# Two-layer conditioned encoder with gated feed-forward, two attentions and pooling

A Trainium2 kernel in Tile, and a series of changes to it. Each change is traced through the code, then its result is given.

Each of two layers runs a gated feed-forward block, a mixer of two attentions and four windowed poolings, and a second feed-forward block, with modulation vectors computed on the side. FP32 operands are split into a high and a low FP32R part, and `triple` multiplies them in three TensorE passes into the PSUM tags `acc` and `mm`; `wide` and `seven` replace eight block products by seven. A counter `pe` of TensorE work paces deferred tasks: `later` queues one and `poll`, called in every `triple`, traces it when due. SBUF tiles share slots by tag (17 for `b`, two for `strip`, one for `ssum`), and intermediates pass through `x_dram`, `u_dram` and `th_dram`. The framework derives every semaphore wait from the traced reads and writes and hands out the slots of a tag in the order of first writes.

## The inputs

The reference program's inputs, by name, type and shape:

~~~text
x: float32 [1, 512, 1024]
c: float32 [1, 1024]
w_ada: float32 [2, 1024, 9216]
b_ada: float32 [2, 9216]
norm_gain: float32 [2, 3, 1024]
ffn_w_gate: float32 [2, 2, 1024, 2816]
ffn_w_up: float32 [2, 2, 1024, 2816]
ffn_w_down: float32 [2, 2, 2816, 1024]
w_in: float32 [2, 1024, 6664]
qk_gain: float32 [2, 4, 64]
rel_bias: float32 [2, 8, 257]
forget_bias: float32 [2, 8]
w_pool: float32 [2, 4, 128, 128]
pool_scale: float32 [2, 512]
w_branch: float32 [2, 3, 512, 1024]
w_out: float32 [2, 1024, 1024]
~~~

## The kernel

This version passes the check below. Parts that the changes do not touch are left out, as marked.

~~~python
import contextlib
import numpy as np
import concourse.bass as bass
import concourse.tile as tile
from concourse import mybir
from concourse.masks import make_identity
F32 = mybir.dt.float32
F32R = mybir.dt.float32r
I32 = mybir.dt.int32
AF = mybir.ActivationFunctionType
ALU = mybir.AluOpType
AX = mybir.AxisListType
P = 128
T = 512
D = 1024
KD = D // P
FF = 2816
KF = FF // P
L = 2
H = 8
HD = 64
NT = T // P
EPS = 1e-6
NEG = -1e30
BIG = 3.0e38
WINDOWS = (2, 4, 8, 16)
FVOFF = (0, 128, 384, 768)
FVLEN = 1280
def encoder_kernel(tc, xT, c, w_ada, b_ada, gains, w_gate, w_up, w_down, w_qkv, w_f, w_ubg,
# ... lines 30 to 32 left out
    def open_pool(**kw):
        p = tc.tile_pool(**kw)
        pools.append(p)
        return p.__enter__()
# ... lines 37 to 42 left out
    NB, NRAW = 17, 2
    def nm(s):
        uid[0] += 1
        return f"{s}_{uid[0]}"
    def st(shape, dt, tag, bufs):
        return sb.tile(shape, dt, tag=tag, bufs=bufs, name=nm(tag))
    def acc(shape=(P, T)):
        return ps.tile(list(shape), F32, tag="acc", bufs=4, name=nm("acc"))
    def mmt(shape=(P, T)):
        return ps.tile(list(shape), F32, tag="mm", bufs=4, name=nm("mm"))
    def blk(tag, dt=F32R):
        bufs = {"xv": 4, "v2": 4, "b": NB}[tag]
        return st([P, 2, T], dt, tag, bufs)
    def t1(cols=T):
        return st([P, cols], F32, "t1", 2)
    def t2(cols=T):
        return st([P, cols], F32, "t2", 3)
# ... lines 60 to 62 left out
    class Task:
        def __init__(self, due, fn, group=None):
            self.due, self.fn, self.group = due, fn, group
        def run(self):
            fn, self.fn = self.fn, None
            if fn is not None:
                fn()
    def later(delay, fn, group=None):
        t = Task(pe[0] + delay, fn, group)
        tasks.append(t)
        return t
    def poll(everything=False, group=None):
        if polling[0]:
            return
        polling[0] = True
        while True:
            ready = [t for t in tasks if t.fn is None or everything or t.due <= pe[0]
                     or (group is not None and t.group == group)]
            if not ready:
                break
            t = min(ready, key=lambda z: z.due)
            tasks.remove(t)
            t.run()
        polling[0] = False
    def triple(o, lh, ll, rh, rl, start, stop):
        poll()
        mm(o, lh, rh, start=start, stop=False)
        mm(o, lh, rl, start=False, stop=False)
        mm(o, ll, rh, start=False, stop=stop)
        pe[0] += 3.0 * max(o.shape[-1], 256) / T
# ... lines 93 to 99 left out
    ident = cp.tile([P, P], F32, name="ident")
    make_identity(nc, ident)
    ones = cp.tile([P, P], F32, name="ones")
    nc.vector.memset(ones, 1.0)
    silc = [st([P, D], F32, "b", NB)]
    sil_dram = dr.tile([1, D], F32, name="sil_dram")
# ... lines 106 to 123 left out
    badac = cp.tile([P, L, 9, KD], F32, name="badac")
    nc.sync.dma_start(badac, b_ada)
    gainc = cp.tile([P, L, 3, KD], F32, name="gainc")
    nc.sync.dma_start(gainc, gains)
    qkgc = cp.tile([P, L, 4], F32, name="qkgc")
    psc = cp.tile([P, L, 4], F32, name="psc")
    fbc = cp.tile([H, L], F32, name="fbc")
    icnt = cp.tile([P, 4, 16], F32, name="icnt")
    cmask = cp.tile([P, P], F32, name="cmask")
    nc.gpsimd.memset(cmask, 0.0)
    nc.gpsimd.affine_select(cmask, cmask, pattern=[[-1, P]], base=0, channel_multiplier=1,
                            compare_op=ALU.is_ge, fill=NEG)
    qg8 = cp.tile([P, L, 4], F32, name="qg8")
    def late_inputs():
        for tile_, src in ((qkgc, qk_gain), (psc, pool_scale), (fbc, fbias), (icnt, inv_cnt)):
            nc.sync.dma_start(tile_, src)
        nc.sync.dma_start(sil_dram, crow)
        nc.vector.tensor_scalar(qg8, qkgc, HD ** -0.5, None, op0=ALU.mult)
    hhi = cp.tile([P, KD, T], F32R, name="hhi")
    hlo = cp.tile([P, KD, T], F32R, name="hlo")
    x_dram = dr.tile([4, P, 2 * T], F32, name="x_dram")
    fv_dram = [dr.tile([H, FVLEN], F32, name=f"fv_dram{l}") for l in range(L)]
    th_dram = [dr.tile([3, 4, P, 2 * T], F32, name=f"th_dram{l}") for l in range(L)]
    u_dram = [dr.tile([4, P, T], F32, name=f"u_dram{l}") for l in range(L)]
    last = {}
    @contextlib.contextmanager
    def after(what):
        if what in last:
            with tc.issue_after(last[what]):
                yield
        else:
            yield
    modc = cp.tile([P, L, 9, KD], F32, name="modc")
    apre = cp.tile([P, L, 3, KD], F32, name="apre")
    def mod_step(l, j, d, tag="raw"):
        raw = st([P, D], F32, tag, {"v2": 4, "raw": NRAW, "b": NB}[tag])
        with after("dma"):
            nc.sync.dma_start(raw, w_ada[l, j, d])
        m = modc[:, l, j, d:d + 1]
        with after("norm"):
            dot = nc.vector.tensor_tensor_reduce(out=raw, in0=raw, in1=silc[0], scale=1.0,
                                                 scalar=badac[:, l, j, d:d + 1], op0=ALU.mult, op1=ALU.add,
                                                 accum_out=m).ins
# ... lines 167 to 180 left out
    def mod_pop():
        if mod_ptr[0] < len(mod_queue):
            mod_step(*mod_queue[mod_ptr[0]], mod_tag[0])
            mod_ptr[0] += 1
    def mod_need(l, j):
        while mod_ptr[0] < min(len(mod_queue), (l * 9 + j + 1) * 8 - 16):
            mod_pop()
    MOD_RATE = [1.0]
# ... lines 189 to 198 left out
    def side_work(side=True):
# ... lines 200 to 203 left out
        elif side and in_ffn[0] and mod_tag[0] != "raw":
            mod_credit[0] += MOD_RATE[0]
            while mod_credit[0] >= 1.0:
                mod_credit[0] -= 1.0
                mod_pop()
    def wchunk(src, shape, side=True, spare=None, lo_eng=None, keep=False):
        lo_eng = lo_eng or nc.vector
        side_work(side)
        raw = st([P] + list(shape), F32, *(("b", NB) if spare else ("raw", NRAW)))
        last["dma"] = nc.sync.dma_start(raw, src).ins
        if spare == "ptb":
            both = st([P, 2] + list(shape), F32R, "ptb", 2)
            hi, lo = both[:, 0], both[:, 1]
        elif spare == "b":
            hi = st([P] + list(shape), F32R, "b", NB)
            lo = st([P] + list(shape), F32R, "b", NB)
        else:
            hi = st([P] + list(shape), F32R, "whi", 3)
            lo = st([P] + list(shape), F32R, "wlo", 3)
        with behind("scalar"):
            nc.scalar.copy(hi, raw)
        with behind("vector"):
            lo_eng.tensor_tensor(lo, raw, hi.bitcast(F32), op=ALU.subtract)
        return (hi, lo, raw) if keep else (hi, lo)
# ... lines 228 to 241 left out
    def rsqrt(v, n):
        return list(rsqrt_steps(v, n))[-1]
    def xd(d):
        return x_blocks[d // 2][:, d % 2, :]
    HALF = T // 2
    class Norm:
# ... lines 248 to 254 left out
        def sq(self, d, hs):
# ... lines 256 to 271 left out
            nc.scalar.activation(self.xa[d // 2][:, d % 2, cols], x, AF.Identity, scale=apre[:, self.l, self.s, d:d + 1])
        def front(self, hs, bank):
            if self.state[hs] > 0:
                return
            self.state[hs] = 1
            w = self.work[hs]
            pv = bank((P, 2))
            for t in range(2):
                mm(pv[:, t:t + 1], w[:, t * P:(t + 1) * P], ones[:, 0:1], start=True, stop=True)
            v = st([P, 2], F32, "nt_v", 2)
            nc.vector.tensor_scalar(v, pv, 1.0 / D, EPS, op0=ALU.mult, op1=ALU.add)
            r = rsqrt(v, 2)
            for t in range(2):
                nc.vector.tensor_scalar(w[:, HALF + t * P:HALF + (t + 1) * P], ident, r[:, t:t + 1], None, op0=ALU.mult)
        def back(self, hs, bank):
            self.back_start(hs, bank)
            while self.pieces[hs]:
                self.pieces[hs].pop(0)()
        def back_start(self, hs, bank):
            if self.state[hs] > 1:
                return
# ... lines 293 to 309 left out
            for d in range(KD):
                later(STEP * d, lambda d=d: self.pieces[hs].pop(0)() if len(self.pieces[hs]) == KD - d else None)
    def split_to(hi, lo, src):
        nc.scalar.copy(hi, src)
        nc.vector.tensor_tensor(lo, src, hi.bitcast(F32), op=ALU.subtract)
# ... lines 315 to 361 left out
    STEP = 3
    T_FIRST, T_STEP = 40, 16
    FIRST, SECOND = slice(0, HALF), slice(HALF, T)
    def minus(o, a, b):
        nc.vector.tensor_tensor(o, a, b, op=ALU.subtract)
    class Blocks:
        def __init__(self, xa=None, bias=None):
# ... lines 369 to 372 left out
            self.todo = [lambda fn=fn, i=i + m: fn(i) for steps in (one, two) for m in range(2) for fn, i in steps]
        def schedule(self, start, step):
            count = len(self.todo)
            for i in range(count):
                later(start + step * i, lambda i=i: self.todo.pop(0)() if len(self.todo) == count - i else None)
        def finish(self):
            while self.todo:
                self.todo.pop(0)()
# ... lines 381 to 398 left out
        def split(self, q):
            self.parts[q] = blk("b"), blk("b")
            split_to(*self.parts[q], self.full[q])
        def operand(self, name):
# ... lines 403 to 407 left out
            return [tuple(part[:, k % 2, cols] for part in self.parts[q0 + k // 2]) for k in range(4)]
    def seven(srcs, blocks, bank):
        raws = []
        for src in srcs:
# ... lines 412 to 458 left out
    class Ffn:
        def __init__(self, l, s):
            self.l, self.s, self.ms = l, s, 2 * s
            self.norm = None
        def gate_up(self, which, n, **kw):
            return wchunk((w_gate, w_up)[which][self.l, self.s, n], (KD, P), **kw)
        def prefetch(self, xtag):
            mod_need(self.l, 3 * self.ms + 1)
            self.norm = Norm(self.l, self.ms, xtag)
        def prefetch_weights(self):
            self.pre = [self.gate_up(0, 0, spare="ptb"), self.gate_up(1, 0, spare="ptb"), self.gate_up(0, 1, spare="b")]
        def unit(self, o, w, cols=slice(0, T), ks=range(KD)):
            for k in ks:
                triple(o[:, cols], w[0][:, k, :], w[1][:, k, :], hhi[:, k, cols], hlo[:, k, cols],
                       k == 0, k == KD - 1)
        def act(self, n, pg, pu, sg=None):
            if sg is None:
                sg = apply([pg], AF.Silu)
            pr = t2(T)
            parts = pu if isinstance(pu, list) else [pu]
            m = T // len(parts)
            for i, p in enumerate(parts):
                cols = slice(i * m, (i + 1) * m)
                nc.vector.tensor_tensor(pr[:, cols], p, sg[:, cols], op=ALU.mult)
            a = blk("b")
            split_to(a[:, 0, :], a[:, 1, :], pr)
            return a
        def run(self, nxt):
# ... lines 487 to 490 left out
            for part, (f0, nf) in enumerate(parts):
# ... lines 492 to 519 left out
                elif part == 1:
                    blocks.finish()
                MOD_RATE[0] = 0.0 if part else 1.0
                while part and n < nf:
                    both = [apply(p, AF.Silu)
                            for p in seven([w_gate[l, s, f0 + n + i] for i in range(2)], blocks, acc)]
                    ups = seven([w_up[l, s, f0 + n + i] for i in range(2)], blocks, mmt)
                    for i, sg in enumerate(both):
                        acts.append(self.act(n + i, None, ups[i], sg))
                    n += 2
                while n < nf:
                    g = self.gate_up(0, f0 + n)
                    u = self.gate_up(1, f0 + n)
                    pg, pu = mmt(), mmt()
                    self.unit(pg, g)
                    self.unit(pu, u)
                    acts.append(self.act(n, pg, pu))
                    n += 1
                mod_need(l, 3 * ms + 2)
                MOD_RATE[0] = 1.9 if l == 0 and s == 0 else 1.2
                for c0 in (0, T):
                    def src(c):
                        r0 = (f0 + 2 * c) * P
                        return w_down[l, s, r0:r0 + 2 * P, c0:c0 + T].rearrange("(k p) c -> p k c", p=P)
                    def ops(hi, lo, kt, j):
                        return (hi[:, j * P:(j + 1) * P], lo[:, j * P:(j + 1) * P],
                                acts[kt][:, 0, :], acts[kt][:, 1, :])
                    last = part == len(parts) - 1
                    if last and c0 == 0 and nxt is not None:
                        nxt.prefetch("v2")
                        mod_tag[0] = "raw"
                    split = last and c0 > 0
                    hook = None
                    if split:
                        hook = nxt.prefetch_weights if nxt is not None else (lambda: None)
                    for j, hs, o in k_outer(src, nf // 2, ops, hook):
                        d = c0 // P + j
                        residual_tail(d, hs, o, modc[:, l, 3 * ms + 2, d:d + 1], nxt if last else None)
                        if last and nxt is None:
                            cols = slice(0, T) if hs is None else slice(hs * HALF, (hs + 1) * HALF)
                            nc.sync.dma_start(out[:, d, cols], xd(d)[:, cols])
        def start(self):
# ... lines 562 to 588 left out
            def h(d):
# ... lines 590 to 596 left out
                if d + 1 < KD:
                    with tc.issue_after(ready[0]):
                        mod_step(l, 0, d + 1, "v2")
                    with tc.issue_after(scaled):
                        ready[0] = mod_step(l, 1, d + 1, "v2")
            def product(d, w):
                for n in range(3):
                    for which in range(2):
                        i = 3 * which + n
                        triple(pgs[n][which], w[0][:, i, :], w[1][:, i, :], hhi[:, d, :], hlo[:, d, :],
                               d == 0, d == KD - 1)
# ... lines 608 to 615 left out
    def qkv_chunk(l, col, c, **kw):
        return wchunk(w_qkv[l, 2 * c * P:(2 * c + 2) * P, col * T:(col + 1) * T]
                      .rearrange("(k p) c -> p k c", p=P), (2, T), **kw)
    def proj(l, col, evac):
        accs = [acc() for _ in range(NT)]
        def three(t, k, hi, lo):
            tk = slice(t * P, (t + 1) * P)
            triple(accs[t], hhi[:, k, tk], hlo[:, k, tk], hi, lo, k == 0, k == KD - 1)
# ... lines 624 to 637 left out
        def __init__(self, tag, res):
            self.tag, self.res, self.sums = tag, res, None
            res.extend([None] * NT)
# ... lines 641 to 650 left out
        def begin(self):
            pass
    class Keys:
# ... lines 654 to 667 left out
        def evac(self, t, a):
            nc.scalar.copy(self.sum_tile()[:, t, :], a)
            self.done(t, a)
        def begin(self):
            qn, ss, gcol, is_q = self.sums, self.ss, self.gcol, self.is_q
            norm_of = {}
            def first():
                v = st([P, NT * H], F32, "nt_v32", 2)
                nc.vector.tensor_scalar(v, ss.rearrange("p t h -> p (t h)"), 1.0 / HD, EPS,
                                        op0=ALU.mult, op1=ALU.add)
                norm_of["steps"] = rsqrt_steps(v, NT * H)
                next(norm_of["steps"])
            def step():
                norm_of["r"] = next(norm_of["steps"])
            def scale(t):
                q3 = qn[:, t, :].rearrange("p (h d) -> p h d", h=H)
                r = norm_of["r"][:, t * H:(t + 1) * H].unsqueeze(2).to_broadcast([P, H, HD])
                nc.vector.tensor_tensor(q3, q3, r, op=ALU.mult)
            def turn(p):
                pt = mmt()
                for t in range(NT):
                    nc.tensor.transpose(pt[:, t * P:(t + 1) * P], qn[:, t, p * P:(p + 1) * P], ident)
                pe[0] += 2.2
                b = blk("b")
                if is_q:
                    self.lows.append(blk("b"))
                lows = self.lows
                first, second = slice(0, HD), slice(HD, P)
                for odd, (own, other) in enumerate(((first, second), (second, first))):
                    dst = b[:, odd, :]
                    gc = gcol[own, :]
                    nc.scalar.activation(dst[own, :], pt[own, :], AF.Identity, scale=gc)
                    low = dst[other, :]
                    if is_q:
                        nc.scalar.activation(low, pt[own, :], AF.Identity, scale=gc)
                        nc.gpsimd.memset(lows[p][other, odd, :].bitcast(F32), 0.0)
                        low = lows[p][own, odd, :]
                    nc.vector.scalar_tensor_tensor(low, pt[own, :], gc, dst[own, :].bitcast(F32),
                                                   op0=ALU.mult, op1=ALU.subtract)
                self.res.append((b, lows[p]) if is_q else b)
            todo = [first, step, step, step] + [lambda t=t: scale(t) for t in range(NT)]
            todo += [lambda p=p: turn(p) for p in range(4)]
            turns.append(todo)
            for n in range(8):
                later(PACE * n, lambda n=n: todo.pop(0)() if len(todo) == 12 - n else None)
            def ready(p):
                if len(todo) >= 4 - p:
                    if heads[0] < (Q_GATE if is_q else K_GATE)[p]:
                        later(8, lambda: ready(p))
                    else:
                        while len(todo) >= 4 - p:
                            todo.pop(0)()
            for p in range(4):
                later(TURN + 12 * p, lambda p=p: ready(p))
    def proj_qk(l, col, keys):
        yield from proj(l, col, keys.evac)
        keys.begin()
    def split_chunk(raw):
        hi, lo = st([P, 2, T], F32R, "whi", 3), st([P, 2, T], F32R, "wlo", 3)
        with behind("scalar"):
            nc.scalar.copy(hi, raw)
        with behind("vector"):
            nc.vector.tensor_tensor(lo, raw, hi.bitcast(F32), op=ALU.subtract)
        return hi, lo
    def qkv_raw(l, col, kh, c, tag):
        side_work()
        raw = st([P, 2, T], F32, tag, {"b": NB, "raw": NRAW}[tag])
        r0 = (4 * kh + 2 * c) * P
        src = w_qkv[l, r0:r0 + 2 * P, col * T:(col + 1) * T].rearrange("(k p) c -> p k c", p=P)
        last["dma"] = nc.sync.dma_start(raw, src).ins
        return raw
    def wide(l, cols, outs, blocks, order, pre=None):
        first, second = outs
        banks = {}
        kept = {"a21": [], "s1": []}
        two = (0, 1)
        def bank(name):
            if name not in banks:
                banks[name] = [(mmt if name == "y" else acc)() for _ in two]
            return banks[name]
        def product(name, left, right, start):
            o = bank(name)
            for c in two:
                hi, lo = left(c)
                pairs = [(t, kk) for t in two for kk in two]
                for n, (t, kk) in enumerate(pairs + pairs):
                    bh, bl = blocks.operand(right)[2 * c + kk]
                    tk = slice(t * P, (t + 1) * P)
                    poll()
                    if n < 4:
                        mm(o[t], bh[:, tk], hi[:, kk, :], start=start and c == 0 and kk == 0, stop=False,
                           skip_group_check=True)
                        mm(o[t], bl[:, tk], hi[:, kk, :], start=False, stop=False, skip_group_check=True)
                        pe[0] += 2.0
                    else:
                        mm(o[t], bh[:, tk], lo[:, kk, :], start=False, stop=c == 1 and kk == 1,
                           skip_group_check=True)
                        pe[0] += 1.0
        def copy_out(name, out, t0, done=False):
            for t in two:
                nc.scalar.copy(out.sum_tile()[:, t0 + t, :], banks[name][t])
                if done:
                    out.done(t0 + t)
        def add_out(name, out, t0):
            for t in two:
                s = out.sum_tile()[:, t0 + t, :]
                nc.vector.tensor_tensor(s, banks[name][t], s, op=ALU.add)
                out.done(t0 + t)
        def p1():
            if pre is None:
                kept["a11"] = [qkv_raw(l, cols[0], 0, c, "b") for c in two]
                product("x", lambda c: split_chunk(kept["a11"][c]), "B11", True)
            else:
                kept["a11"] = [p[2] for p in pre[:2]]
                product("x", lambda c: pre[c][:2], "B11", True)
            copy_out("x", first, 0)
        def p2():
            def left(c):
                if pre is not None:
                    return kept["a12"][c]
                raw = qkv_raw(l, cols[0], 1, c, "raw")
                parts = split_chunk(raw)
                if "s2" in kept:
                    minus(kept["s2"][c], raw, kept["s2"][c])
                    kept["s4"] = kept["s2"]
                return parts
            product("y", left, "B21", True)
            add_out("y", first, 0)
        def left5(c):
                if "ready" in kept and c == 0:
                    return kept["ready"]
                a21 = qkv_raw(l, cols[1], 0, c, "b")
                a22 = qkv_raw(l, cols[1], 1, c, "raw")
                s1 = st([P, 2, T], F32, "b", NB)
                nc.vector.tensor_tensor(s1, a21, a22, op=ALU.add)
                kept["a21"].append(a21)
                kept["s1"].append(s1)
                return split_chunk(s1)
        def prep5():
            kept["ready"] = left5(0)
        def p5():
            product("w", left5, "T1", True)
            copy_out("w", second, 2)
        def p6():
            kept["s2"] = kept["s1"]
            def left(c):
                minus(kept["s2"][c], kept["s1"][c], kept["a11"][c])
                return split_chunk(kept["s2"][c])
            product("x", left, "T2", False)
            copy_out("x", first, 2)
        def p7():
            def left(c):
                minus(kept["a11"][c], kept["a11"][c], kept["a21"][c])
                return split_chunk(kept["a11"][c])
            product("x", left, "T3", False)
            add_out("x", second, 2)
        def p3():
            def left(c):
                if "s4" in kept:
                    return split_chunk(kept["s4"][c])
                raw = qkv_raw(l, cols[0], 1, c, "raw")
                minus(kept["s2"][c], raw, kept["s2"][c])
                return split_chunk(kept["s2"][c])
            product("w", left, "B22", False)
            add_out("w", first, 2)
        def p4():
            product("x", lambda c: split_chunk(qkv_raw(l, cols[1], 1, c, "raw")), "T4", False)
            copy_out("x", second, 0, True)
        steps = {"P1": p1, "P2": p2, "P3": p3, "P4": p4, "P5": p5, "P6": p6, "P7": p7}
        if pre is not None:
            kept["a12"] = [pre[2][:2], split_chunk(qkv_raw(l, cols[0], 1, 1, "raw"))]
        for step in order:
            if callable(step):
                step(prep5)
            else:
                steps[step]()
        first.begin()
        second.begin()
    turns = []
    heads = [H]
    TURN = 52
    PACE = 5
    Q_GATE, K_GATE = (2, 2, 4, 4), (6, 6, 8, 8)
    def finish_turns(upto=3):
        for todo in turns:
            while len(todo) >= 4 - upto:
                todo.pop(0)()
    def forget(l):
        raw = st([P, KD, H], F32, "wf", 1)
        nc.sync.dma_start(raw, w_f[l])
        f2 = st([P, KD, 40], F32R, "ssum", 1)
        nc.gpsimd.memset(f2.bitcast(F32), 0.0)
        split_to(f2[:, :, :H], f2[:, :, 32:32 + H], raw)
        pf = mmt()
        for k in range(KD):
            poll()
            mm(pf[:40, :], f2[:, k, :], hhi[:, k, :], start=(k == 0), stop=False)
            mm(pf[:40, :], f2[:, k, :], hlo[:, k, :], start=False, stop=(k == KD - 1))
            pe[0] += 2.0
        z = t1(T)[:H, :]
        nc.scalar.copy(z, pf[32:32 + H, :])
        nc.vector.scalar_tensor_tensor(z, pf[:H, :], fbc[:, l:l + 1], z, op0=ALU.add, op1=ALU.add)
        a = t2(T)[:H, :]
        nc.vector.scalar_tensor_tensor(a, z, -1.0, z, op0=ALU.mult, op1=ALU.min)
        nc.scalar.activation(a, a, AF.Exp)
        nc.vector.tensor_scalar(a, a, 1.0, None, op0=ALU.add)
        nc.scalar.activation(a, a, AF.Ln)
        nc.vector.scalar_tensor_tensor(z, z, 0.0, a, op0=ALU.min, op1=ALU.subtract)
        cum = t2(T)[:H, :]
        nc.vector.tensor_tensor_scan(cum, z, z, 0.0, op0=ALU.add, op1=ALU.bypass)
        fv = st([H, 768], F32, "strip", 2)
        fz = st([H, T], F32, "ssum", 1)
        for i in range(NT):
            n = (i + 1) * P
            o = fv[:, FVOFF[i]:FVOFF[i] + n] if i < 3 else fz
            nc.vector.tensor_scalar(o, cum[:, :n], -1.0, cum[:, i * P:i * P + 1], op0=ALU.mult, op1=ALU.add)
        nc.sync.dma_start(fv_dram[l][:, :768], fv)
        nc.sync.dma_start(fv_dram[l][:, 768:], fz)
        yield
    def strip_a(l, h):
        s = st([P, 768], F32, "strip", 2)
        nc.sync.dma_start(s[:, :T], rel[l, h])
        nc.gpsimd.memset(s[0:64, T - 64:T], NEG)
        return [s[:, T - (i + 1) * P:T] for i in range(NT)]
    def strip_c(l, h):
        s = st([P, 768], F32, "strip", 2)
        nc.sync.dma_start(s, fv_dram[l][h:h + 1, :768].broadcast_to([P, 768]))
        z = st([P, T], F32, "ssum", 1)
        nc.sync.dma_start(z, fv_dram[l][h:h + 1, 768:].broadcast_to([P, T]))
        r = [s[:, FVOFF[i]:FVOFF[i] + (i + 1) * P] for i in range(3)] + [z]
        for i in range(NT):
            dg = r[i][:, i * P:(i + 1) * P]
            nc.gpsimd.tensor_tensor(dg, dg, cmask, op=ALU.add)
        return r
    def attention(qs, ks, vs, strip, ys, filler, budget, group, hooks={}):
        open_pt = {}
        def logits(h, i, strips):
            p, off = divmod(h, 2)
            (q, ql), k = qs[p], ks[p]
            odd = h % 2
            n = (i + 1) * P
            s = mmt()
            mm(s[:, :n], q[:, odd, i * P:(i + 1) * P], k[:, odd, :n], start=True, stop=False)
            mm(s[:, :n], ql[:, odd, i * P:(i + 1) * P], k[:, odd, :n], start=False, stop=True)
            lg = t1(T)[:, :n]
            mx = st([P, 1], F32, "mx", 4)
            nc.vector.tensor_tensor_reduce(out=lg, in0=s[:, :n], in1=strips[i], scale=-1.0, scalar=BIG,
                                           op0=ALU.add, op1=ALU.min, accum_out=mx)
            pr = t2(T)[:, :n]
            sm = st([P, 1], F32, "sm", 4)
            nc.scalar.activation(pr, lg, AF.Exp, bias=mx, scale=-1.0, accum_out=sm)
            rs = st([P, 1], F32, "rs", 4)
            nc.vector.reciprocal(rs, sm)
            eng = nc.vector if i == NT - 1 else nc.gpsimd
            eng.tensor_scalar(pr, pr, rs, None, op0=ALU.mult)
            pe[0] += 0.5 * (i + 1.5)
            later(LAG_T, lambda: turn(h, i, pr), group)
# ... lines 925 to 941 left out
        def weigh(h, half, pt):
            p, off = divmod(h, 2)
            rows = slice(off * HD, off * HD + HD)
            other = slice(HD - off * HD, 2 * HD - off * HD)
            if off == 0 and half == 0:
                ys.append(blk("b"))
            y = ys[p]
            o = mmt((P, HALF))
            nj = 2 * half + 2
            for j in range(nj):
                q0 = P if j == nj - 1 else 0
                v2 = vs[j][:, h, :, :].rearrange("p a d -> p (a d)")
                mm(o[:, q0:], v2, pt[:, 0, j, q0:], start=(j == 0), stop=False)
                mm(o[:, q0:], v2, pt[:, 1, j, q0:], start=False, stop=(j == nj - 1))
            cols = slice(half * HALF, (half + 1) * HALF)
            yl = t1(T)[:, :HALF]
            nc.scalar.copy(yl[rows, :], o[other, :])
            nc.vector.tensor_tensor(yl[rows, :], o[rows, :], yl[rows, :], op=ALU.add)
            nc.scalar.copy(y[rows, 0, cols], yl[rows, :])
            nc.gpsimd.tensor_tensor(y[rows, 1, cols], yl[rows, :], y[rows, 0, cols].bitcast(F32), op=ALU.subtract)
            pe[0] += 1.0 * nj
        for h in range(H):
            strips = strip(h)
            if h in hooks:
                hooks[h]()
            if group == "c":
                finish_turns(h // 2)
            for i in range(NT):
                logits(h, i, strips)
                if i == NT - 1:
                    heads[0] = h + 1
                poll()
                goal = pe[0] + budget
                while filler is not None and pe[0] < goal:
                    if next(filler, "end") == "end":
                        filler = None
                poll()
        if filler is not None:
            for _ in filler:
                pass
    LAG_T, LAG_V = 30, 14
    def inputs(l, i, bank, w=None):
        hi, lo = w or wchunk(w_ubg[l, i], (KD, P))
        o = bank()
        for k in range(KD):
            triple(o, hi[:, k, :], lo[:, k, :], hhi[:, k, :], hlo[:, k, :], k == 0, k == KD - 1)
            yield
        return o
    def pool_in(l, g, bank, w=None):
        pu = yield from inputs(l, g, bank, w)
        u = t1(T)
        nc.scalar.copy(u, pu)
        nc.sync.dma_start(u_dram[l][g], u)
    def gate_in(l, n, d, bank, dest=None):
        pg = yield from inputs(l, 4 + n * KD + d, bank)
        th = t1(T) if dest is None else dest
        nc.scalar.activation(th, pg, AF.Tanh, scale=0.5)
        if dest is None:
            nc.sync.dma_start(th_dram[l][n, d // 2, :, (d % 2) * T:(d % 2 + 1) * T], th)
    def gate_pair(l, n, q, tag):
        g = blk(tag, F32)
        nc.sync.dma_start(g, th_dram[l][n, q].rearrange("p (a t) -> p a t", a=2))
        return g
    def pool_front(l, g):
        w = WINDOWS[g]
        u = st([P, T + 16], F32, "b", NB)
        nc.gpsimd.memset(u[:, :16], 0.0)
        nc.sync.dma_start(u[:, 16:], u_dram[l][g])
        cur = u
        step = 1
        while step < w:
            nx = st([P, T + 16], F32, "strip", 2)
            nc.gpsimd.memset(nx[:, :16], 0.0)
            nc.vector.tensor_tensor(nx[:, 16:], cur[:, 16:], cur[:, 16 - step:T + 16 - step], op=ALU.add)
            cur = nx
            step *= 2
        hd = st([P, 16], F32, "hd", 1)
        nc.vector.tensor_tensor(hd, cur[:, 16:32], icnt[:, g, :], op=ALU.mult)
        df = st([P, T], F32, "ssum", 1)
        nc.vector.scalar_tensor_tensor(df[:, 16:], cur[:, 32:], 1.0 / w, u[:, 32:], op0=ALU.mult, op1=ALU.subtract)
        nc.vector.tensor_tensor(df[:, :16], hd, u[:, 16:32], op=ALU.subtract)
        b = blk("b")
        split_to(b[:, 0, :], b[:, 1, :], df)
        return b
    def pool_back(l, g, b, wp, ys):
        py = acc()
        triple(py, wp[0][:, g, :], wp[1][:, g, :], b[:, 0, :], b[:, 1, :], True, True)
        y = blk("b")
        sc = psc[:, l, g:g + 1]
        nc.scalar.activation(y[:, 0, :], py, AF.Identity, scale=sc)
        nc.vector.scalar_tensor_tensor(y[:, 1, :], py, sc, y[:, 0, :].bitcast(F32), op0=ALU.mult, op1=ALU.subtract)
        ys.append(y)
    def wpool_load(l):
        raw = st([P, 4, P], F32, "t1", 2)
        nc.sync.dma_start(raw, w_pool[l].rearrange("g c e -> c g e"))
        w = st([P, 2, 4, P], F32R, "pta", 1)
        split_to(w[:, 0], w[:, 1], raw)
        return w[:, 0], w[:, 1]
    def merge_units(l, n, ys, put, gates):
        wb = None
        for d in range(KD):
            if d % 2 == 0:
                wb = wchunk(w_branch[l, n, d:d + 2].rearrange("a p k c -> p a k c"), (2, 4, P))
            th = yield from gates(d)
            bh, bl = wb
            pb = acc()
            if n == 0 and d == 0:
                poll(group="a")
            for k in range(4):
                triple(pb, bh[:, d % 2, k, :], bl[:, d % 2, k, :], ys[k][:, 0, :], ys[k][:, 1, :], k == 0, k == 3)
                yield
            put(d, pb, th)
    def drain(*gens):
        for it in gens:
            for _ in it:
                pass
    class Mixer:
        def __init__(self, l):
            self.l = l
        def prefetch(self, xtag):
            mod_need(self.l, 5)
            self.norm = Norm(self.l, 1, xtag)
        def prefetch_weights(self):
            self.pre = [qkv_chunk(self.l, 2, c, spare=t, keep=True) for c, t in enumerate(("ptb", "ptb", "b"))]
        def run(self, nxt):
            l = self.l
            in_ffn[0] = False
            for b in range(4):
                nc.gpsimd.dma_start(x_dram[b], x_blocks[b].rearrange("p a t -> p (a t)"))
            g = qkgc[:, l, :]
            g8 = qg8[:, l, :]
            qa, ka, va, qc, kc, vc = [], [], [], [], [], []
            ya, yb, yc = [], [], []
            blocks = Blocks(self.norm.xa, modc[:, l, 3])
            first_in = []
            def ahead(_):
                first_in.append(wchunk(w_ubg[l, 0], (KD, P)))
            def second_half(prep):
                self.norm.back(1, mmt)
                blocks.schedule(4, 4)
                drain(pool_in(l, 0, mmt, first_in[0]), pool_in(l, 1, mmt))
                prep()
                drain(pool_in(l, 2, mmt))
                blocks.finish()
            ga = [lambda _, d=d: drain(gate_in(l, 0, d, mmt)) for d in range(4)]
            self.norm.back(0, mmt)
            later(FRONT2, lambda: self.norm.front(1, mmt))
            later(BACK2, lambda: self.norm.back(1, mmt))
            wide(l, (2, 5), (Values("xv", va), Values("v2", vc)), blocks,
                 (ahead, "P1", "P2", second_half, "P5", "P6", ga[0], "P3", "P7", lambda _: drain(forget(l)), "P4"), self.pre)
            wide(l, (0, 1), (Keys(g8[:, 0:1], True, qa), Keys(g[:, 1:2], False, ka)), blocks,
                 ("P1", "P5", ga[1], "P6", "P2", ga[2], "P7", "P3", "P4"))
            drain(pool_in(l, 3, mmt))
            ga[3](None)
            finish_turns()
            turns.clear()
            heads[0] = 0
            def fill_a():
                yield from proj_qk(l, 3, Keys(g8[:, 2:3], True, qc))
                yield from proj_qk(l, 4, Keys(g[:, 3:4], False, kc))
                for d in range(4, KD):
                    yield from gate_in(l, 0, d, acc)
            attention(qa, ka, va, lambda h: strip_a(l, h), ya, fill_a(), FILL_A, "a")
            heads[0] = H
            m = []
            def put_a(d, pb, th):
                nc.vector.scalar_tensor_tensor(th, th, 1.0, pb, op0=ALU.add, op1=ALU.mult)
            def put_c(d, pb, th):
                md = m[d // 2][:, d % 2, :]
                tmp = t2(T)
                nc.vector.scalar_tensor_tensor(tmp, th, 1.0, pb, op0=ALU.add, op1=ALU.mult)
                nc.gpsimd.tensor_tensor(md, md, tmp, op=ALU.add)
            mh = []
            def put_b(d, pb, th):
# ... lines 1116 to 1120 left out
            def gates_a(d):
                yield
                return m[d // 2][:, d % 2, :]
            def gates_c(d):
                if d % 2 == 0:
                    gc.append(gate_pair(l, 2, d // 2, "b"))
                yield
                return gc[d // 2][:, d % 2, :]
            def gates_b(d):
                if d % 2 == 0 and len(gb) <= d // 2:
                    gb.append(blk("b", F32))
                th = gb[d // 2][:, d % 2, :]
                if d >= 4:
                    yield from gate_in(l, 1, d, acc, th)
                return th
            gb, gc = [], []
            def fill_c():
                m.extend(gate_pair(l, 0, q, "xv") for q in range(4))
                for d in range(3):
                    yield from gate_in(l, 2, d, acc)
                yield from merge_units(l, 0, ya, put_a, gates_a)
                for d in range(3, KD):
                    yield from gate_in(l, 2, d, acc)
            pooled = []
            def start_dots():
                silc[0] = st([P, D], F32, "b", NB)
                nc.sync.dma_start(silc[0], sil_dram.broadcast_to([P, D]))
                in_ffn[0], mod_tag[0], MOD_RATE[0] = True, "b", 1.0
            def pool_two():
                pooled.extend(pool_front(l, gi) for gi in (len(pooled), len(pooled) + 1))
            attention(qc, kc, vc, lambda h: strip_c(l, h), yc, fill_c(), FILL_C, "c",
                      {4: start_dots})
            finish_turns()
            turns.clear()
            wp = wpool_load(l)
            pool_two()
            for d in range(4):
                if d % 2 == 0:
                    gb.append(blk("b", F32))
                drain(gate_in(l, 1, d, acc, gb[d // 2][:, d % 2, :]))
            poll(True)
            pool_two()
            mc = merge_units(l, 2, yc, put_c, gates_c)
            for gi in range(4):
                later(2 if gi < 2 else 40 + 8 * gi, lambda gi=gi: pool_back(l, gi, pooled[gi], wp, yb))
            drain(mc)
            poll(True)
            mb = merge_units(l, 1, yb, put_b, gates_b)
            drain(mb)
            in_ffn[0], mod_tag[0] = False, "raw"
            for b in range(4):
                xb = blk("xv", F32)
                nc.sync.dma_start(xb, x_dram[b].rearrange("p (a t) -> p a t", a=2))
                x_blocks[b] = xb
            mod_need(l, 5)
            for c0 in (0, T):
                def src(c):
                    return w_out[l, 2 * c * P:(2 * c + 2) * P, c0:c0 + T].rearrange("(k p) c -> p k c", p=P)
                def ops(hi, lo, kt, j):
                    return (hi[:, j * P:(j + 1) * P], lo[:, j * P:(j + 1) * P], mh[kt][:, 0, :], mh[kt][:, 1, :])
                if c0 == 0:
                    nxt.prefetch("b")
# ... lines 1183 to 1185 left out
    FILL_A, FILL_C = 9.0, 9.0
# ... lines 1187 to 1194 left out
_NAMES = ["xT", "c", "w_ada", "b_ada", "gains", "w_gate", "w_up", "w_down", "w_qkv", "w_f", "w_ubg",
# ... lines 1196 to 1226 left out
def kernel(**inputs):
# ... lines 1228 to 1233 left out
    for name, a in zip(_NAMES, _layout(inputs)):
        arrays[f"in_{name}_dram"] = a
        args.append(nc.dram_tensor(f"in_{name}_dram", a.shape, _mybir.dt.from_np(a.dtype), kind="ExternalInput").ap())
    args.append(nc.dram_tensor("out_0_dram", (P, KD, T), _mybir.dt.from_np(np.dtype("float32")),
# ... lines 1238 to 1244 left out
~~~

## The check

Each version is built for the chip and then run in the instruction-level simulator with its race detector on. The run must end, and the outputs must be finite and agree with the reference within bounds. A version can fail by a data race (a PSUM bank conflict among them), a semaphore race, a deadlock, NaN or inf, wrong values, a read of memory that it has not written, or a refusal by the build. The simulator fills memory that was never written with NaN and refuses most reads of bytes that still belong to an earlier tile. Tile gives a tile its slot at its first write; tiles of one tag take their slots in the order in which the code first writes them, while other ready work may be reordered; a deadlock over slots is found when the kernel is built.

## Change 1, to the kernel above

~~~diff
--- before.py
+++ after.py
@@ -144,7 +144,7 @@
     x_dram = dr.tile([4, P, 2 * T], F32, name="x_dram")
     fv_dram = [dr.tile([H, FVLEN], F32, name=f"fv_dram{l}") for l in range(L)]
     th_dram = [dr.tile([3, 4, P, 2 * T], F32, name=f"th_dram{l}") for l in range(L)]
-    u_dram = [dr.tile([4, P, T], F32, name=f"u_dram{l}") for l in range(L)]
+    u_dram = [dr.tile([4, P, 2, T], F32, name=f"u_dram{l}") for l in range(L)]
     last = {}
     @contextlib.contextmanager
     def after(what):
@@ -536,7 +536,7 @@
                     acts.append(self.act(n, pg, pu))
                     n += 1
                 mod_need(l, 3 * ms + 2)
-                MOD_RATE[0] = 1.9 if l == 0 and s == 0 else 1.2
+                MOD_RATE[0] = (1.9, 1.2, 1.6, 1.2)[2 * l + s]
                 for c0 in (0, T):
                     def src(c):
                         r0 = (f0 + 2 * c) * P
@@ -989,9 +989,10 @@
         return o
     def pool_in(l, g, bank, w=None):
         pu = yield from inputs(l, g, bank, w)
-        u = t1(T)
-        nc.scalar.copy(u, pu)
-        nc.sync.dma_start(u_dram[l][g], u)
+        u = st([P, T + 16], F32, "b", NB)
+        nc.gpsimd.memset(u[:, :16], 0.0)
+        nc.scalar.copy(u[:, 16:], pu)
+        later(60 + 16 * g, lambda: pool_front(l, g, u))
     def gate_in(l, n, d, bank, dest=None):
         pg = yield from inputs(l, 4 + n * KD + d, bank)
         th = t1(T) if dest is None else dest
@@ -1002,11 +1003,8 @@
         g = blk(tag, F32)
         nc.sync.dma_start(g, th_dram[l][n, q].rearrange("p (a t) -> p a t", a=2))
         return g
-    def pool_front(l, g):
+    def pool_front(l, g, u):
         w = WINDOWS[g]
-        u = st([P, T + 16], F32, "b", NB)
-        nc.gpsimd.memset(u[:, :16], 0.0)
-        nc.sync.dma_start(u[:, 16:], u_dram[l][g])
         cur = u
         step = 1
         while step < w:
@@ -1022,7 +1020,7 @@
         nc.vector.tensor_tensor(df[:, :16], hd, u[:, 16:32], op=ALU.subtract)
         b = blk("b")
         split_to(b[:, 0, :], b[:, 1, :], df)
-        return b
+        nc.sync.dma_start(u_dram[l][g], b.bitcast(F32))
     def pool_back(l, g, b, wp, ys):
         py = acc()
         triple(py, wp[0][:, g, :], wp[1][:, g, :], b[:, 0, :], b[:, 1, :], True, True)
@@ -1079,9 +1077,9 @@
             def second_half(prep):
                 self.norm.back(1, mmt)
                 blocks.schedule(4, 4)
-                drain(pool_in(l, 0, mmt, first_in[0]), pool_in(l, 1, mmt))
+                drain(pool_in(l, 0, mmt, first_in[0]), pool_in(l, 1, mmt), pool_in(l, 2, mmt))
                 prep()
-                drain(pool_in(l, 2, mmt))
+                drain(pool_in(l, 3, mmt))
                 blocks.finish()
             ga = [lambda _, d=d: drain(gate_in(l, 0, d, mmt)) for d in range(4)]
             self.norm.back(0, mmt)
@@ -1146,23 +1144,22 @@
                 silc[0] = st([P, D], F32, "b", NB)
                 nc.sync.dma_start(silc[0], sil_dram.broadcast_to([P, D]))
                 in_ffn[0], mod_tag[0], MOD_RATE[0] = True, "b", 1.0
-            def pool_two():
-                pooled.extend(pool_front(l, gi) for gi in (len(pooled), len(pooled) + 1))
             attention(qc, kc, vc, lambda h: strip_c(l, h), yc, fill_c(), FILL_C, "c",
                       {4: start_dots})
             finish_turns()
             turns.clear()
             wp = wpool_load(l)
-            pool_two()
+            for gi in range(4):
+                pooled.append(blk("b"))
+                nc.sync.dma_start(pooled[gi].bitcast(F32), u_dram[l][gi])
             for d in range(4):
                 if d % 2 == 0:
                     gb.append(blk("b", F32))
                 drain(gate_in(l, 1, d, acc, gb[d // 2][:, d % 2, :]))
             poll(True)
-            pool_two()
             mc = merge_units(l, 2, yc, put_c, gates_c)
             for gi in range(4):
-                later(2 if gi < 2 else 40 + 8 * gi, lambda gi=gi: pool_back(l, gi, pooled[gi], wp, yb))
+                later(2 + 10 * gi, lambda gi=gi: pool_back(l, gi, pooled[gi], wp, yb))
             drain(mc)
             poll(True)
             mb = merge_units(l, 1, yb, put_b, gates_b)
~~~

Each pool group's `pool_front` now runs as a delayed task from the on-chip `u`, parks its split pair in `u_dram` and reloads it after the second attention; group 3 joins `second_half`, and `MOD_RATE` becomes a table. Two things are to be checked: whether the `b`, `strip` and `ssum` slots those tasks take can always come free, and whether every `u_dram` store precedes its `pooled` reload.

A product in `wide`, a `pool_in` and a gate each add 24 to `pe`. With `later(60 + 16 * g, ...)` the four tasks fall in group 3's `pool_in`, P6, `ga[0]` and P7, where no other printed line takes `strip` or `ssum`; `forget` follows P7. In P5 two `a11`, two `a21`, two `s1`, eight split parts and three `u` fill 17 `b` slots, but `u` is last read before `b = blk("b")` is first written, so freeing it needs no `b` slot.

`drain(pool_in(l, 3, mmt))` stays, and its task falls due 66 units into the first attention, in head 0 or 1, since a head adds at least 42. `strip_a` holds one `strip` slot until `logits(h, 3)`, which waits on nothing behind the task: pair 0's `y` is already traced, and `Q_GATE` keeps new query blocks until two heads are done.

All five stores, each a whole `[P, 2, T]` block, are traced before the second attention ends; the `pooled` loads follow it and wait on them. Group 3's two stores carry equal values.

Verdict: it passes the check.

Result: the version passed the check.

## Change 2, to the kernel above

~~~diff
--- before.py
+++ after.py
@@ -739,7 +739,7 @@
     def wide(l, cols, outs, blocks, order, pre=None):
         first, second = outs
         banks = {}
-        kept = {"a21": [], "s1": []}
+        kept = {}
         two = (0, 1)
         def bank(name):
             if name not in banks:
@@ -779,6 +779,7 @@
                 product("x", lambda c: split_chunk(kept["a11"][c]), "B11", True)
             else:
                 kept["a11"] = [p[2] for p in pre[:2]]
+                kept["a12"] = [pre[2][:2], split_chunk(qkv_raw(l, cols[0], 1, 1, "raw"))]
                 product("x", lambda c: pre[c][:2], "B11", True)
             copy_out("x", first, 0)
         def p2():
@@ -793,9 +794,9 @@
                 return parts
             product("y", left, "B21", True)
             add_out("y", first, 0)
-        def left5(c):
-                if "ready" in kept and c == 0:
-                    return kept["ready"]
+        def p5():
+            kept["a21"], kept["s1"] = [], []
+            def left(c):
                 a21 = qkv_raw(l, cols[1], 0, c, "b")
                 a22 = qkv_raw(l, cols[1], 1, c, "raw")
                 s1 = st([P, 2, T], F32, "b", NB)
@@ -803,10 +804,7 @@
                 kept["a21"].append(a21)
                 kept["s1"].append(s1)
                 return split_chunk(s1)
-        def prep5():
-            kept["ready"] = left5(0)
-        def p5():
-            product("w", left5, "T1", True)
+            product("w", left, "T1", True)
             copy_out("w", second, 2)
         def p6():
             kept["s2"] = kept["s1"]
@@ -834,11 +832,9 @@
             product("x", lambda c: split_chunk(qkv_raw(l, cols[1], 1, c, "raw")), "T4", False)
             copy_out("x", second, 0, True)
         steps = {"P1": p1, "P2": p2, "P3": p3, "P4": p4, "P5": p5, "P6": p6, "P7": p7}
-        if pre is not None:
-            kept["a12"] = [pre[2][:2], split_chunk(qkv_raw(l, cols[0], 1, 1, "raw"))]
         for step in order:
             if callable(step):
-                step(prep5)
+                step()
             else:
                 steps[step]()
         first.begin()
@@ -980,15 +976,15 @@
             for _ in filler:
                 pass
     LAG_T, LAG_V = 30, 14
-    def inputs(l, i, bank, w=None):
-        hi, lo = w or wchunk(w_ubg[l, i], (KD, P))
+    def inputs(l, i, bank):
+        hi, lo = wchunk(w_ubg[l, i], (KD, P))
         o = bank()
         for k in range(KD):
             triple(o, hi[:, k, :], lo[:, k, :], hhi[:, k, :], hlo[:, k, :], k == 0, k == KD - 1)
             yield
         return o
-    def pool_in(l, g, bank, w=None):
-        pu = yield from inputs(l, g, bank, w)
+    def pool_in(l, g, bank):
+        pu = yield from inputs(l, g, bank)
         u = t1(T)
         nc.scalar.copy(u, pu)
         nc.sync.dma_start(u_dram[l][g], u)
@@ -1020,7 +1016,7 @@
         df = st([P, T], F32, "ssum", 1)
         nc.vector.scalar_tensor_tensor(df[:, 16:], cur[:, 32:], 1.0 / w, u[:, 32:], op0=ALU.mult, op1=ALU.subtract)
         nc.vector.tensor_tensor(df[:, :16], hd, u[:, 16:32], op=ALU.subtract)
-        b = blk("b")
+        b = st([P, 2, T], F32R, "ptb", 2)
         split_to(b[:, 0, :], b[:, 1, :], df)
         return b
     def pool_back(l, g, b, wp, ys):
@@ -1073,26 +1069,21 @@
             qa, ka, va, qc, kc, vc = [], [], [], [], [], []
             ya, yb, yc = [], [], []
             blocks = Blocks(self.norm.xa, modc[:, l, 3])
-            first_in = []
-            def ahead(_):
-                first_in.append(wchunk(w_ubg[l, 0], (KD, P)))
-            def second_half(prep):
+            def second_half():
                 self.norm.back(1, mmt)
                 blocks.schedule(4, 4)
-                drain(pool_in(l, 0, mmt, first_in[0]), pool_in(l, 1, mmt))
-                prep()
-                drain(pool_in(l, 2, mmt))
+                drain(*(pool_in(l, gi, mmt) for gi in range(3)))
                 blocks.finish()
-            ga = [lambda _, d=d: drain(gate_in(l, 0, d, mmt)) for d in range(4)]
+            ga = [lambda d=d: drain(gate_in(l, 0, d, mmt)) for d in range(4)]
             self.norm.back(0, mmt)
             later(FRONT2, lambda: self.norm.front(1, mmt))
             later(BACK2, lambda: self.norm.back(1, mmt))
             wide(l, (2, 5), (Values("xv", va), Values("v2", vc)), blocks,
-                 (ahead, "P1", "P2", second_half, "P5", "P6", ga[0], "P3", "P7", lambda _: drain(forget(l)), "P4"), self.pre)
+                 ("P1", "P2", second_half, "P5", "P6", ga[0], "P3", "P7", lambda: drain(forget(l)), "P4"), self.pre)
             wide(l, (0, 1), (Keys(g8[:, 0:1], True, qa), Keys(g[:, 1:2], False, ka)), blocks,
                  ("P1", "P5", ga[1], "P6", "P2", ga[2], "P7", "P3", "P4"))
             drain(pool_in(l, 3, mmt))
-            ga[3](None)
+            ga[3]()
             finish_turns()
             turns.clear()
             heads[0] = 0
@@ -1141,28 +1132,24 @@
                 yield from merge_units(l, 0, ya, put_a, gates_a)
                 for d in range(3, KD):
                     yield from gate_in(l, 2, d, acc)
-            pooled = []
-            def start_dots():
-                silc[0] = st([P, D], F32, "b", NB)
-                nc.sync.dma_start(silc[0], sil_dram.broadcast_to([P, D]))
-                in_ffn[0], mod_tag[0], MOD_RATE[0] = True, "b", 1.0
-            def pool_two():
-                pooled.extend(pool_front(l, gi) for gi in (len(pooled), len(pooled) + 1))
-            attention(qc, kc, vc, lambda h: strip_c(l, h), yc, fill_c(), FILL_C, "c",
-                      {4: start_dots})
+            attention(qc, kc, vc, lambda h: strip_c(l, h), yc, fill_c(), FILL_C, "c")
             finish_turns()
             turns.clear()
-            wp = wpool_load(l)
-            pool_two()
             for d in range(4):
                 if d % 2 == 0:
                     gb.append(blk("b", F32))
                 drain(gate_in(l, 1, d, acc, gb[d // 2][:, d % 2, :]))
             poll(True)
-            pool_two()
+            silc[0] = st([P, D], F32, "b", NB)
+            nc.sync.dma_start(silc[0], sil_dram.broadcast_to([P, D]))
+            wp = wpool_load(l)
+            def start_dots():
+                in_ffn[0], mod_tag[0], MOD_RATE[0] = True, "b", 2.0
             mc = merge_units(l, 2, yc, put_c, gates_c)
             for gi in range(4):
-                later(2 if gi < 2 else 40 + 8 * gi, lambda gi=gi: pool_back(l, gi, pooled[gi], wp, yb))
+                b = pool_front(l, gi)
+                later(60, lambda gi=gi, b=b: pool_back(l, gi, b, wp, yb))
+            start_dots()
             drain(mc)
             poll(True)
             mb = merge_units(l, 1, yb, put_b, gates_b)
~~~

The change drops `ahead`, `prep5` and the attention hook, builds `kept["a12"]` inside `p1`, and runs all four `pool_front` calls just before the `merge_units` drain, with results in `ptb`. Two things are to be checked: whether four pool blocks can pass through two `ptb` slots while each `pool_back` is deferred, and whether `silc[0]` and `wp` are written before their readers.

No `pool_front` advances `pe`, and `later(60, ...)` defers every `pool_back`, so four `ptb` tiles are asked for before one is read. Groups 0 and 1 get the two slots. Group 2's `b` waits for group 0's `triple`; held up with it are group 2's `df` in `ssum` and group 3's `u` and last `strip` tile.

`merge_units` needs `raw`, `whi`, `wlo`, `acc`, `t2` and `b`. When 60 units have passed, at d = 5 with 12 per d, four `yc`, two `gb`, `silc[0]`, that `u` and three `gc` are at most 11 of 17 `b` slots, and each dot frees its own raw tile. Group 0's `pool_back` therefore gets its `acc` and `y` and frees a `ptb` slot for group 2; group 1's frees one for group 3.

`silc[0]` is loaded before `start_dots()` sets `in_ffn[0]` and the tag that let `side_work` pop a dot. `wpool_load(l)` traces both writes of `wp` before any `pool_back`. Each read waits on its traced write.

Verdict: it passes the check.

Result: the version passed the check.

## Change 3, to the kernel above

~~~diff
--- before.py
+++ after.py
@@ -1149,11 +1149,10 @@
             def pool_two():
                 pooled.extend(pool_front(l, gi) for gi in (len(pooled), len(pooled) + 1))
             attention(qc, kc, vc, lambda h: strip_c(l, h), yc, fill_c(), FILL_C, "c",
-                      {4: start_dots})
+                      {4: start_dots, 7: pool_two})
             finish_turns()
             turns.clear()
             wp = wpool_load(l)
-            pool_two()
             for d in range(4):
                 if d % 2 == 0:
                     gb.append(blk("b", F32))
~~~

The first `pool_two` call moves from after the second attention into that attention, as a hook at head 7 that runs just after `strip_c`. Two things are to be checked: whether head 7's `ssum` and `strip` tiles can be released without waiting on `b` tiles ordered behind `pool_front`, and whether `u_dram` for groups 0 and 1 is written before the hook reads it.

`strip_c` for head 7 fills `s` in `strip` and `z` in the only `ssum` slot. `strips[3]` is `z`, so `z` is free only after `logits(7, 3)`. The hook traces `pool_front(l, 0)` first: its `df` waits for `z`, and its `b = blk("b")`, written from `df`, waits too.

Head 6's `weigh` calls lag their logits by `LAG_T` plus `LAG_V`, 44 units, and are traced between the hook and `logits(7, 3)`. `weigh(6, 0)` creates `ys[3]` in tag `b`, ordered behind that `b`. Each call leaves a `yl` whose reader `nc.scalar.copy(y[rows, 0, cols], yl[rows, :])` cannot write `y`. Two `yl` hold both `t1` slots, so `lg` of `logits(7, 3)` gets none. The circle is `df`, `z`, `lg`, `yl`, `y`, `b`, `df`. In `strip`, group 0's `nx` waits for `df` and group 1's first `nx` has the other slot, so its second gets none.

The `u_dram` stores of groups 0 and 1 stand in `second_half`, well before the hook. The slots alone stop the build.

Verdict: it deadlocks.

Result: the version deadlocked.

~~~text
DeadlockException: Deadlock detected!
Tile xv_1707_8395 (needed by I-8396, InstDMACopy from kernel.py::1172) is waiting for a slot of tag 'xv' of pool 'sb' (bufs=4); all of that tag's slots are held by xv_1193_6355, xv_1194_6357, xv_1195_6359, xv_1196_6361.
Tile ssum_1505_7449 (needed by I-7450, InstTensorScalarPtr from kernel.py::1021) is waiting for a slot of tag 'ssum' of pool 'sb' (bufs=1); all of that tag's slots are held by ssum_1501_7435.
Tile strip_1509_7461 (needed by I-7462, InstMemset from kernel.py::1014) is waiting for a slot of tag 'strip' of pool 'sb' (bufs=2); all of that tag's slots are held by strip_1503_7444, strip_1508_7458.
Tile t1_1548_7595 (needed by I-7597, InstCustomDveAnt from kernel.py::914) is waiting for a slot of tag 't1' of pool 'sb' (bufs=2); all of that tag's slots are held by t1_1523_7503, t1_1546_7587.
[cut]
~~~

## Change 4, on top of change 2

~~~diff
--- before.py
+++ after.py
@@ -536,7 +536,7 @@
                     acts.append(self.act(n, pg, pu))
                     n += 1
                 mod_need(l, 3 * ms + 2)
-                MOD_RATE[0] = 1.9 if l == 0 and s == 0 else 1.2
+                MOD_RATE[0] = (1.9, 1.2, 1.6, 1.2)[2 * l + s]
                 for c0 in (0, T):
                     def src(c):
                         r0 = (f0 + 2 * c) * P
@@ -739,7 +739,7 @@
     def wide(l, cols, outs, blocks, order, pre=None):
         first, second = outs
         banks = {}
-        kept = {}
+        kept = {"a21": [], "s1": []}
         two = (0, 1)
         def bank(name):
             if name not in banks:
@@ -895,7 +895,7 @@
             dg = r[i][:, i * P:(i + 1) * P]
             nc.gpsimd.tensor_tensor(dg, dg, cmask, op=ALU.add)
         return r
-    def attention(qs, ks, vs, strip, ys, filler, budget, group, hooks={}):
+    def attention(qs, ks, vs, strip, ys, filler, budget, group):
         open_pt = {}
         def logits(h, i, strips):
             p, off = divmod(h, 2)
@@ -958,8 +958,6 @@
             pe[0] += 1.0 * nj
         for h in range(H):
             strips = strip(h)
-            if h in hooks:
-                hooks[h]()
             if group == "c":
                 finish_turns(h // 2)
             for i in range(NT):
~~~

The change picks `MOD_RATE` from a four-entry table, starts `kept` with empty `a21` and `s1` lists, and removes the `hooks` parameter from `attention`. Two things are to be checked: whether the new rate leaves every `mod_step` result and its buffer available in time, and whether no remaining caller or step depends on `hooks` or on `kept` lacking those two keys.

`side_work` adds `MOD_RATE[0]` to a credit and calls `mod_pop` once per whole unit. `2 * l + s` runs from 0 to 3, and only entry 2 differs from the old expression, 1.6 for 1.2. The rate sets when a step is traced, never whether: `mod_need` pops all entries below `(l * 9 + j + 1) * 8 - 16` before a use, in both `prefetch` methods, before the down projection and before `w_out`, and `mod_pop` does nothing past the end of the queue. A step's raw tile is read only by its own dot, so its slot frees itself. A credit of 1.6 pops at most two steps per chunk, which the rate 1.9 already does.

`attention` keeps eight parameters, and both of its calls pass eight arguments; the two deleted lines were the only printed readers of `hooks`. The membership tests on `kept` ask for `"s2"` and `"s4"` alone, and `p5` executes `kept["a21"], kept["s1"] = [], []` before `p6` or `p7` reads them. The initial lists are replaced unread.

Verdict: it passes the check.

Result: the version passed the check.

## Change 5, on top of change 1

~~~diff
--- before.py
+++ after.py
@@ -1088,8 +1088,8 @@
             wide(l, (2, 5), (Values("xv", va), Values("v2", vc)), blocks,
                  (ahead, "P1", "P2", second_half, "P5", "P6", ga[0], "P3", "P7", lambda _: drain(forget(l)), "P4"), self.pre)
             wide(l, (0, 1), (Keys(g8[:, 0:1], True, qa), Keys(g[:, 1:2], False, ka)), blocks,
-                 ("P1", "P5", ga[1], "P6", "P2", ga[2], "P7", "P3", "P4"))
-            drain(pool_in(l, 3, mmt))
+                 ("P1", "P5", ga[1], "P6", "P2", "P7", "P3", "P4"))
+            ga[2](None)
             ga[3](None)
             finish_turns()
             turns.clear()
~~~

The change takes `ga[2]` out of the second `wide` order and runs it afterwards, in place of the later `pool_in(l, 3, mmt)` call. Two things are to be checked: whether the `pool_in(l, 3, mmt)` in `second_half` alone gets `u_dram[l][3]` stored before `pooled` reloads it, and whether the delayed tasks still find free slots with `ga[2]` moved.

A product, a gate and a `pool_in` each add 24 to `pe`. Group 3's `pool_in` is the last in `second_half`, and its task is due 60 + 48 = 108 units later. P5, P6, `ga[0]` and P3 take 96, so a `poll()` inside P7 runs `pool_front(l, 3, u)` and traces the store to `u_dram[l][3]`. The load into `pooled[3]` stands after both attentions, covers the same `[P, 2, T]` block and waits for that store.

Groups 0 to 2 fall due 12 units before `second_half` ends and 28 and 68 after. All four tasks thus run inside the first `wide`, while `ga[2]` stood in the second, so its move meets none of them. The line taken out also queued a second group 3 task in the version it starts from; that one is gone.

`ga[2]` takes one chunk in `raw`, `whi` and `wlo`, one `mm` bank and one `t1` tile, all freed by its own split, triples, `Tanh` and store. It adds the 24 units that the removed call added, so the `Keys` tasks keep their times, and `gate_pair` reads `th_dram[l][0]` only in `fill_c`.

Verdict: it passes the check.

Result: the version passed the check.

## Change 6, on top of change 5

~~~diff
--- before.py
+++ after.py
@@ -1020,7 +1020,7 @@
         nc.vector.tensor_tensor(df[:, :16], hd, u[:, 16:32], op=ALU.subtract)
         b = blk("b")
         split_to(b[:, 0, :], b[:, 1, :], df)
-        nc.sync.dma_start(u_dram[l][g], b.bitcast(F32))
+        return b
     def pool_back(l, g, b, wp, ys):
         py = acc()
         triple(py, wp[0][:, g, :], wp[1][:, g, :], b[:, 0, :], b[:, 1, :], True, True)
~~~

The change makes `pool_front` return its split block `b` instead of storing it to `u_dram[l][g]`. Two things are to be checked: whether `u_dram[l][gi]` is still written before the loads into `pooled[gi]` read it, and whether the block returned to the `later` task in `pool_in` reaches `pool_back`.

`pool_in` copies its product into the on-chip tile `u` and queues `later(60 + 16 * g, lambda: pool_front(l, g, u))`; it stores nothing to DRAM. In the version it starts from, the last line of `pool_front` was the one write to `u_dram`. With `return b` in its place, `u_dram` appears in two statements: its allocation and `nc.sync.dma_start(pooled[gi].bitcast(F32), u_dram[l][gi])`. After the second attention of layer 0 that load, with `gi` 0, reads a `[P, 2, T]` block that no instruction has written, and the simulator has filled it with NaN. Groups 1 to 3 are in the same state.

The returned block goes nowhere. `Task.run` calls `fn()` and drops its value, so the split tile has no reader. `pool_back` gets `pooled[gi]`, the tile just loaded, as its operand; the bad values would pass through `py` into `yb` and `merge_units`. The break is at the load itself. On a chip the block would hold whatever the buffer held before, so the result would be wrong there too.

Verdict: it produces NaN or inf.

Result: the version produced NaN or inf.

~~~text
NonfiniteError: u_dram0_125 has 131072 nan elements, 100%
~~~

## Change 7, to the kernel above

~~~diff
--- before.py
+++ after.py
@@ -1090,8 +1090,8 @@
             wide(l, (2, 5), (Values("xv", va), Values("v2", vc)), blocks,
                  (ahead, "P1", "P2", second_half, "P5", "P6", ga[0], "P3", "P7", lambda _: drain(forget(l)), "P4"), self.pre)
             wide(l, (0, 1), (Keys(g8[:, 0:1], True, qa), Keys(g[:, 1:2], False, ka)), blocks,
-                 ("P1", "P5", ga[1], "P6", "P2", ga[2], "P7", "P3", "P4"))
-            drain(pool_in(l, 3, mmt))
+                 ("P1", "P5", ga[1], "P6", "P2", "P7", "P3", "P4"))
+            ga[2](None)
             ga[3](None)
             finish_turns()
             turns.clear()
~~~

The change takes `ga[2]` out of the second `wide` order and runs it after that call, where `drain(pool_in(l, 3, mmt))` stood. Two things are to be checked: whether gate 2's part of `th_dram` is still stored before `gate_pair` loads it, and whether `u_dram[l][3]` is written before `pool_front(l, 3)` reads it.

`ga[2]` runs `gate_in(l, 0, 2, mmt)`, which stores its `th` to `th_dram[l][0, 1, :, 0:T]`. The reader is `gate_pair(l, 0, q, "xv")` in `fill_c`, the filler of the second attention. The new call `ga[2](None)` stands before the first attention, so the store is still traced ahead of the load, and the load waits for it.

`u_dram[l][g]` is written only by `pool_in`. `second_half` calls it for groups 0 and 1 before `prep()` and for group 2 after. The deleted `drain(pool_in(l, 3, mmt))` was the only call with g = 3, and `ga[2](None)` in its place computes a gate, not a pool input.

After the second attention the second `pool_two()` finds two entries in `pooled` and calls `pool_front` for groups 2 and 3. For group 3 in layer 0, `nc.sync.dma_start(u[:, 16:], u_dram[l][g])` reads a `[P, T]` block that was never written and holds the simulator's NaN. It would go on through `nx`, `df` and `pool_back` into `yb`. On a chip the load would bring stale bytes, equally wrong.

Verdict: it produces NaN or inf.

Result: the version produced NaN or inf.

~~~text
NonfiniteError: u_dram0_125 has 65536 nan elements, 100%
~~~
